# A change to a kernel

A Trainium2 kernel in raw Bass. Each change is traced through the code before it is run; then its result is given, and at the end why.

## The inputs

From the reference program:

~~~python
D_MODEL = 2048
BATCH = 1
SEQ = 256
DEPTH = 1
GRID_W = 64
CTX_LEN = 256
D_MIX = D_MODEL
D_ATTN = D_MIX // 2
D_RWKV = D_MIX - D_ATTN
HEAD_DIM = 64
N_HEADS_A = D_ATTN // HEAD_DIM
N_KV_HEADS = 4
GQA_GROUP = N_HEADS_A // N_KV_HEADS
WINDOW = 128
BLOCK = 128
BAND = BLOCK + 2 * WINDOW
ROPE_BASE = 10000.0
RWKV_HEAD = 64
N_HEADS_R = D_RWKV // RWKV_HEAD
D_DECAY_LORA = max(32, int(round(1.8 * D_RWKV ** 0.5 / 32)) * 32)
D_AAA_LORA = max(32, int(round(1.8 * D_RWKV ** 0.5 / 32)) * 32)
D_GATE_LORA = max(32, int(round(0.6 * D_RWKV ** 0.8 / 32)) * 32)
D_FF = -(-(8 * D_MODEL) // (3 * 256)) * 256
NORM_EPS = 1e-6
LNX_EPS = 64e-5
MASK_VALUE = -1e30
ATTN_SPLITS = (D_ATTN, N_KV_HEADS * HEAD_DIM, N_KV_HEADS * HEAD_DIM)
RWKV_SPLITS = (D_RWKV, D_RWKV, D_RWKV, D_DECAY_LORA, D_DECAY_LORA, D_AAA_LORA, D_AAA_LORA, D_GATE_LORA)
D_IN_ATTN = sum(ATTN_SPLITS)
D_IN_RWKV = sum(RWKV_SPLITS)
D_IN = D_IN_ATTN + D_IN_RWKV
F32 = jnp.float32
DEPTH_2 = 2
def setup_inputs(seed=0):
    out = dict(first_inputs(seed))
    for name, value in second_inputs(seed + 1).items():
        if name != "x":
            out[name + "_2"] = value
    return out
def setup_inputs(seed=0):
    import zlib
    import numpy as np
    out = dict(_drawn_inputs(seed))
    spreads = {}
    factors = {'attn_sink': 8.0,
     'k_a': 4.019,
     'lnx_g': 7.203,
     'lnx_b': 8.0,
     'norm_b_2': 8.0,
     'mem_norm_g_2': 8.0,
     'kv_norm_g_2': 8.0,
     'final_norm_g_2': 2.727}
    for name, (base, spread) in spreads.items():
        noise = np.random.default_rng([zlib.crc32(name.encode()), seed]).standard_normal(out[name].shape)
        drawn = base * np.exp(spread * noise) if base else spread * noise
        out[name] = jnp.asarray(drawn.astype(out[name].dtype))
    for name, factor in factors.items():
        out[name] = (out[name] * factor).astype(out[name].dtype)
    return out
~~~

## The kernel

This version passes the check below. Parts that the changes do not touch are left out, as marked.

~~~python
import itertools
from collections import Counter
from contextlib import ExitStack
import numpy as np
import concourse.bass as bass
from concourse import mybir
F32 = mybir.dt.float32
F32R = mybir.dt.float32r
ALU = mybir.AluOpType
ACT = mybir.ActivationFunctionType
AX = mybir.AxisListType
MUL, ADD, SUB, MAX = ALU.mult, ALU.add, ALU.subtract, ALU.max
T = 256
# ... lines 14 to 55 left out
    for kg, before in enumerate(BESIDE_NORM):
# ... lines 57 to 121 left out
def rest(g):
# ... lines 123 to 153 left out
        self.key, self.banks, self.wide, self.n = key, banks, wide, None
# ... lines 155 to 157 left out
class Program:
# ... lines 159 to 161 left out
        self.A, self.io, self.out, self.sems, self.table = mem.__getitem__, io, out, sems, table
# ... lines 163 to 165 left out
        self.ps = self.A("ps")
        self.names()
    def sig(self, name, key, by=1):
        self.count[name] += by
        if self.live:
            assert self.table[name, key] == self.count[name], (name, key)
        else:
            assert (name, key) not in self.table, (name, key)
            self.table[name, key] = self.count[name]
        return self.sems[name]
    def wait_ge(self, name, key):
        if not self.live:
            return
        v = self.table[name, key]
        if v > self.seen.get(name, 0):
            self.seen[name] = v
            self.e.wait_ge(self.sems[name], v)
    def own(self):
# ... lines 184 to 202 left out
    def pair(self, b):
        return self.ps[:, b:b + 2, :].rearrange("p b n -> p (b n)")
    def cst(self, name, n):
        o = COLS[name]
        return self.cs[:, o:o + n]
    def names(self):
        A = self.A
        self.cs = A("const")
        self.ident, self.ones, self.blk = self.cst("ident", 128), self.cst("ones", 128), self.cst("blk", 128)
# ... lines 212 to 230 left out
        self.wdad = wk[:, 6144:7168].rearrange("p (c n) -> p c n", c=2)
# ... lines 232 to 239 left out
        self.parts = [wk[:, 7168 + 256 * i:7424 + 256 * i] for i in range(2)]
        self.sink = self.cst("sink", 16)
        self.yT = self.mix[:, 8:16, :]
        self.rwc = A("rwc")
        self.joint = {n: A(n).rearrange("p (x c n) -> p x c n", x=2, c=8) for n in
                      ("T1", "R", "U", "Z")}
        for n in ("lw", "t", "u", "Pinv"):
            self.joint[n] = A(n).rearrange("p (c x n) -> p x c n", c=8, x=2)
        self.PP = A("PP").rearrange("p (x c n) -> p x c n", x=2, c=8)
        self.sets = []
        for p in range(2):
            q = {n: A(n + str(p)).rearrange("p (x c n) -> p x c n", x=2, c=8) for n in
                 ("ar", "AKA", "Xt", "X", "BT")}
            for n in ("btok", "ktok", "vtok"):
                q[n] = A(n + str(p)).rearrange("p (c s n) -> p c s n", c=8, s=2)
# ... lines 255 to 260 stand in the diff
        self.wide = [A("ob")[:, i, :] for i in range(2)]
        self.w2 = [wk[:, 512 * i:512 * i + 512].rearrange("p (c n) -> p c n", c=2) for i in range(10)]
        self.gate_sum = wk[:, 5120:5632].rearrange("p (c n) -> p c n", c=2)
# ... lines 264 to 273 left out
        modulation, memory = self.ada_all(), self.memory_kv()
# ... lines 275 to 358 left out
        before = None
# ... lines 360 to 415 left out
        at = T * (R % 2) if R >= 10 else 0
# ... lines 417 to 433 left out
        for b, at in enumerate(job.banks):
# ... lines 435 to 437 left out
        for at, kg in enumerate(kgs):
# ... lines 439 to 460 left out
    def dense(self):
        self.ada_active = True
        last = []
# ... lines 464 to 478 left out
    def nothing(self, *a):
# ... lines 480 to 483 left out
    ev_shift2 = ev_kA = ev_vA = ev_q = rotate_q = ev_r = ev_gd = ev_mem = ev_x = glu_gate = swiglu = nothing
    reload_x = reload_x2 = begin_retention = begin_dilated = end = nothing
# ... lines 486 to 488 left out
    def take(self):
        self.pairs_taken += 1
        return 2 * (self.pairs_taken % 2)
# ... lines 492 to 497 stand in the diff
    def prepare(self, n):
        self.pre_lw(n, self.take())
        yield
        self.pre_ab(n, self.take())
        yield
        self.pre_decay(n, self.take())
        yield
        self.pre_kd(n)
        yield
        self.pre_kh(n)
        yield
        self.pre_v(n, self.take())
        yield
        self.pre_k(n, self.take())
# ... lines 512 to 530 stand in the diff
        k = self.take()
        self.adv_av(n, k)
        yield
        self.adv_r(n, k)
        yield
        self.adv_u(n, self.take())
# ... lines 537 to 616 left out
    bonus_begin = bonus_a = bonus_k = bonus_v = nothing
    def key_norms(self):
        yield from range(10)
    def key_scales(self):
        yield from range(8)
    def out_mean(self, p):
# ... lines 623 to 629 stand in the diff
        self.m2 += 1
        return m, self.then_rotate(self.gemm(name, nt, range(4), self.halved(kind, acts), "v2" if finish[:3] == "rot" else "v",
                                             lambda j: self.finish(finish, j, m)))
    def then_rotate(self, g):
        for i, _ in enumerate(g):
# ... lines 635 to 666 left out
        for tiles, after in groups:
# ... lines 668 to 677 left out
        before = None
        for tiles, after in groups:
# ... lines 680 to 757 left out
def fc(ap):
    return ap.rearrange("p (c n) -> p c n", c=8)
# ... lines 760 to 766 left out
HALF = (slice(0, 64), slice(64, 128))
class Tensor(Program):
# ... lines 769 to 914 left out
    def key_norms(self):
# ... lines 916 to 919 left out
        for c in range(8):
            self.wait_ge("kk_s", ("sq", c))
# ... lines 922 to 926 left out
    def key_scales(self):
        squares = self.A("sq")
        for c in range(8):
            self.bank(c % 2, "kk_v", ("kk", c))
            self.wait_ge("kk_s", ("wide", c))
# ... lines 932 to 935 left out
    def bonus_a(self, c, k):
        aup = self.A("aup")
# ... lines 938 to 943 left out
    def bonus_v(self, c, k):
# ... lines 945 to 953 left out
        self.e.matmul(self.ps[:, k + 1, 0:256], self.blk, self.rk[:, c % 4, :], start=True, stop=True).then_inc(self.sig("out_mm", (c, "rk")), 1)
    def two_banks(self, k, name, key):
        self.bank(k, name, key)
        self.bank(k + 1, name, key)
        return self.ps[:, k:k + 2, :].rearrange("p x (c n) -> p x c n", c=8)
    def pre_lw(self, n, k):
        wup, wd = self.A("wup"), self.A("lora")[:, 0, 64 * n:64 * n + 64]
        self.wait_ge("kk_s", "lora")
        self.wait_ge("ld_rwkv", 3)
        self.two_banks(k, "pre_v", (n, "lw1"))
        for j in range(2):
            for h in HALF:
# ... lines 966 to 985 stand in the diff
                for d, h in enumerate(HALF):
                    m = self.e.matmul(o[h, s, c, :], lhs(r, s, d, c), rhs(r, s, d, c), start=True, stop=True)
        m.then_inc(self.sig(name, key), 1)
    def turned(self, k, src, key):
        for c in range(8):
            at = 128 * (c % 4)
            m = self.e.transpose(self.ps[:, k + c // 4, at:at + 128], src[:, 128 * c:128 * c + 128], self.ident)
        m.then_inc(self.sig("pre_mm", key), 1)
    def pre_v(self, n, k):
        for c in range(4):
            self.wait_ge("ev_v", (("w_v", c, 0), 1))
        self.wait_ge("pre_s", (n, "vb"))
        self.two_banks(k, "pre_s", (n, "vt"))
        self.turned(k, self.A("lw"), (n, "v"))
    def pre_k(self, n, k):
        self.two_banks(k, "pre_s", (n, "kt"))
        self.wait_ge("pre_v", (n, "kh"))
        self.turned(k, self.A("t"), (n, "k"))
    def pre_b(self, n, k):
        self.two_banks(k, "pre_s", (n, "btok"))
        self.wait_ge("pre_v", (n, "bh"))
        self.turned(k, self.A("u"), (n, "b"))
    def pre_bt(self, n, k):
        bh, ar = self.joint["u"], self.sets[n % 2]["ar"]
        o = self.two_banks(k, "pre_v", (n, "BT"))
        self.wait_ge("pre_v", (n, "ar1"))
        self.by_feature(o, lambda r, s, d, c: bh[r, d, c, :], lambda r, s, d, c: ar[r, d, c, :], "pre_mm", (n, "bt"))
    def pre_x(self, n, k):
        bh, ar = self.joint["u"], self.sets[n % 2]["ar"]
        o = self.two_banks(k, "pre_v", (n, "X1"))
        self.by_feature(o, lambda r, s, d, c: ar[r, d, c, :], lambda r, s, d, c: bh[r, d, c, :], "pre_mm", (n, "x"))
    def pre_ak(self, n, k):
# ... lines 1018 to 1037 stand in the diff
                    m = self.e.matmul(o[r, d, a, :], q["BT"][h, s, 2 * a + t, :], q["X"][h, s, 2 * a + t, :], start=True, stop=True)
        m.then_inc(self.sig("inv_mm", (n, lv, s, "T1")), 1)
    def inv_x(self, n, lv, s):
        q, T1, o = self.sets[n % 2], self.joint["T1"], self.x_bank(s).rearrange("p t (a n) -> p t a n", a=4)
        self.wait_ge("inv_v", (n, lv, s, "T1"))
        for a in range(4):
            for t, r in enumerate(HALF):
                for d, h in enumerate(HALF):
# ... lines 1046 to 1056 left out
            at = 128 * (a % 2)
            m = self.e.transpose(o[:, a // 2, at:at + 128], X[:, 128 * a:128 * a + 128], self.ident)
        m.then_inc(self.sig("inv_mm", (n, lv, s, "Xt")), 1)
# ... lines 1060 to 1066 stand in the diff
                for d, h in enumerate(HALF):
                    m = self.e.matmul(o[HALF[c % 2], d, 4 * s + c // 2, :], q["AKA"][h, s, c, :], q["vtok"][h, c, s, :],
                                      start=s == 0 and c < 2, stop=n == 0, skip_group_check=True)
        if n == 0:
            m.then_inc(self.sig("adv_mm", (n, "R")), 1)
    def adv_r(self, n, k):
        q, Z, o = self.sets[n % 2], self.joint["Z"], self.r_out
# ... lines 1074 to 1086 left out
    def adv_u(self, n, k):
        q, R = self.sets[n % 2], self.joint["R"]
# ... lines 1089 to 1097 left out
        m.then_inc(self.sig("adv_mm", (n, "U")), 1)
# ... lines 1099 to 1110 left out
    def solved(self, h, s, c):
        return self.joint["U"][h, c % 2, 4 * s + c // 2, :]
    def adv_z(self, n, k):
        o = self.two_banks(k, "adv_v", (n, "z1" if n else "z"))
        self.wait_ge("pre_s", (n, "kt"))
        self.by_token(o, self.tokens_of(n, "ktok"), self.tokens_of(n, "vtok"), True, False)
        self.wait_ge("pre_s", (n, "btok"))
        self.wait_ge("adv_s", (n, "U"))
        self.by_token(o, self.tokens_of(n, "btok"), self.solved, False, True).then_inc(self.sig("adv_mm", (n, "Z")), 1)
# ... lines 1120 to 1126 stand in the diff
                    m = self.e.matmul(o[r, d, c, :], Z[r, d, c, :], q["arr"][r, d, c, :], start=c == 0, stop=False, skip_group_check=True)
        m.then_inc(self.sig("adv_mm", (n, "YZ")), 1)
# ... lines 1129 to 1135 stand in the diff
    def out_mean(self, p):
        y = self.yT[:, 2 * p:2 * p + 2, :].rearrange("p c n -> p (c n)")
        self.wait_fence(self.f1)
        self.bank(4 + p, "out_s", (p, "rt"))
        self.e.matmul(self.X(p), self.blk, y, start=True, stop=True).then_inc(self.sig("out_mm", (p, "m")), 1)
        yield
        self.wait_ge("out_s", (p, "sq"))
        self.e.matmul(self.X(p), self.blk, self.wide[p % 2], start=True, stop=True).then_inc(self.sig("out_mm", (p, "v")), 1)
# ... lines 1144 to 1237 left out
        at = lambda m: self.ring[m % len(self.ring)]
# ... lines 1239 to 1271 left out
class Scalar(Program):
    own_sem, end_sem = "own_s", "end_s"
    def act(self, out, in_, func, **kw):
        return self.e.activation(out, in_, func, **kw)
# ... lines 1276 to 1298 left out
        return self.act(out, in_, ACT.Sqrt, scale=scale, bias=self.cst("eps", 2)[:, i:i + 1])
# ... lines 1300 to 1339 left out
    def ev_shift2(self, job, dst, c, f):
        self.wait_ge("mm", job.n)
        self.wait_ge("gain_v", "ts")
        for fb in range(2):
            self.act(dst[:, c + fb, :], self.G(job.banks[fb]), ACT.Copy,
                     scale=self.ts_rem[:, f + fb:f + fb + 1]).then_inc(self.sig("own_part", (job.key, fb)), 1)
# ... lines 1346 to 1365 left out
    def ev_r(self, job, n):
        self.wait_ge("mm", job.n)
        self.wait_fence(self.hb_free)
        for fb in range(2):
            f = 2 * n + fb
            self.act(self.rT[:, f, :], self.G(job.banks[0])[:, 256 * fb:256 * fb + 256], ACT.Copy,
                     scale=self.ts_rem[:, f:f + 1]).then_inc(self.sig("own_part", (job.key, fb)), 1)
    def ev_gd(self, job):
        self.wait_ge("mm", job.n)
        self.wait_ge("ada_end", BY_PE[-1])
        for fb in range(2):
            self.act(self.gd[:, fb, :], self.G(job.banks[0])[:, 256 * fb:256 * fb + 256], ACT.Copy,
                     scale=self.ts_rem[:, 26 + fb:27 + fb]).then_inc(self.sig("own_part", (job.key, fb)), 1)
        for fb in range(2):
            self.wait_ge("ev_v", (job.key, fb - 1))
            self.act(self.gd[:, fb, :], self.gd[:, fb, :], ACT.Tanh, scale=0.5).then_inc(self.sig("own_part", (job.key, "t", fb)), 1)
    def attn(self):
        def context(j):
# ... lines 1384 to 1388 left out
            self.act(self.pbuf[j % 2][:, :, 256:512], self.ps[:, 4:6, 256:512], ACT.Copy).then_inc(self.sig("at_s", (j, "c")), 1)
        def soft(j):
            c, p, k = j // 2, self.pbuf[j % 2], 8 * (j % 8)
            self.wait_ge("at_v", (j, "nm"))
            for half in range(2):
                self.act(p[:, half, :], p[:, half, :], ACT.Exp, bias=self.cols[:, k + 2 + half:k + 3 + half],
                         accum_out=self.cols[:, k + 4 + half:k + 5 + half]).then_inc(self.sig("at_s", (j, half, "e")), 1)
            es = self.cols[:, k + 6:k + 8]
            self.wait_ge("at_v", (j, "sink"))
            self.act(es, es, ACT.Exp).then_inc(self.sig("at_s", (j, "es")), 1)
        def transposed(j, half):
            self.wait_ge("at_mm", (j, half, "t"))
            if j >= 2:
                self.wait_ge("at_mm", (j - 2, "o"))
            self.act(self.ptbuf[j % 2][:, half], self.X(2).rearrange("p (b n) -> p b n", b=4), ACT.Copy).then_inc(
                self.sig("at_s", (j, half, "pt")), 1)
        def result(j):
            c, qb = divmod(j, 2)
            if qb:
                self.wait_ge("at_mm", (j, "o"))
                self.act(self.mix[:, c, :], self.X(3)[:, 0:256], ACT.Copy).then_inc(self.sig("at_s", (c, "out")), 1)
# ... lines 1410 to 1426 left out
    def rwkv_load(self):
        self.wait_ge("mod_v", LATE - 1)
        self.e.dma_start(self.A("aup"), self.io["a_up"]).then_inc(self.sig("ld_rwkv", 0, 16), 16)
        self.wait_ge("at_mm", (15, "o"))
        self.wait_ge("at_v", (15, "mask"))
        self.wait_ge("rope_v", (9, "add"))
        for i, (dst, name) in enumerate((("rwc", "rwkv_c"), ("wup", "w_up"), ("w0r", "w0"))):
            self.e.dma_start(self.A(dst), self.io[name]).then_inc(self.sig("ld_rwkv", i + 1, 16), 16)
    def rwkv_lora(self):
        self.wait_ge("ev_v", (("w_wa", 0, 0), 1))
        self.wait_ge("mod_v", LATE - 1)
        f, b = (self.wdad[h].rearrange("p l (o n) -> p l o n", o=2) for h in HALF)
# ... lines 1439 to 1446 stand in the diff
        self.wait_fence(self.hb_free)
        for c in range(8):
            if c >= 2:
                self.wait_ge("kk_mm", c - 2)
            self.act(self.A("sq2")[:, c % 2, :], self.kT[:, c, :], ACT.Square, scale=self.cst("k_k", 8)[:, c:c + 1]).then_inc(self.sig("kk_s", ("sq", c)), 1)
# ... lines 1452 to 1456 left out
        self.act(flat, flat, ACT.Sqrt).then_inc(self.sig("kk_s", "rt"), 1)
        yield
    def key_scales(self):
        inverse = self.A("inv")
        self.wait_ge("mm", self.used["HA"])
        for c in range(8):
            self.wait_ge("kk_v", "rc")
            self.act(self.A("sq")[:, c, :].rearrange("p (b h n) -> p b h n", b=4, h=2),
                     inverse[:, :, c, :].unsqueeze(3).to_broadcast([128, 4, 2, 64]), ACT.Copy).then_inc(self.sig("kk_s", ("wide", c)), 1)
            yield
    def bonus_begin(self):
        self.wait_ge("pre_mm", (7, "lw"))
# ... lines 1469 to 1471 left out
        self.wait_ge("pre_mm", (7, "ab"))
        self.wait_ge("pre_v", (7, "arr1"))
        self.wait_ge("inv_mm", (6, 5, 1, "T1"))
    def bonus_a(self, c, k):
# ... lines 1476 to 1478 left out
        for d in range(2):
            at = 32 + 8 * d + c
            self.act(self.th[:, c % 2, d, :], self.ps[:, k + d, 0:256], ACT.Tanh, bias=self.cols[:, at:at + 1],
                     scale=0.5).then_inc(self.sig("out_s", (c, "th" if d else "th0")), 1)
    def bonus_k(self, c):
        rk = self.rk[:, c % 4, :]
        self.wait_ge("out_v", (c, "rk0"))
        self.act(rk, rk, ACT.Identity, scale=self.cols[:, 16 + c:17 + c], bias=self.cols[:, 24 + c:25 + c]).then_inc(self.sig("out_s", (c, "rk1")), 1)
    def bonus_v(self, c, k):
        self.wait_ge("out_mm", (c, "gate"))
        self.act(self.A(f"gate{c // 4}")[:, c % 4, :], self.ps[:, k, 0:256], ACT.Copy).then_inc(self.sig("out_s", (c, "gate")), 1)
# ... lines 1490 to 1494 left out
    def pre_lw(self, n, k):
        lw = self.A("lw")
        self.wait_ge("pre_v", (n, "lw1"))
        self.act(lw, lw, ACT.Tanh, scale=0.5).then_inc(self.sig("pre_s", (n, "lw0")), 1)
        self.wait_ge("pre_s", (n, "lw0"))
        self.act(lw, lw, ACT.Identity, scale=-0.5 * DECAY, bias=self.A("hk")[:, 16:17]).then_inc(self.sig("pre_s", (n, "lw")), 1)
    def pre_ab(self, n, k):
        t = self.A("t")
# ... lines 1503 to 1516 stand in the diff
    def pre_v(self, n, k):
        self.wait_ge("pre_mm", (n, "v"))
        self.wait_done(n)
        self.act(self.A(f"vtok{n % 2}"), self.pair(k), ACT.Copy).then_inc(self.sig("pre_s", (n, "vt")), 1)
    def pre_k(self, n, k):
        self.wait_ge("pre_mm", (n, "k"))
        self.act(self.A(f"ktok{n % 2}"), self.pair(k), ACT.Copy).then_inc(self.sig("pre_s", (n, "kt")), 1)
    def pre_b(self, n, k):
        self.wait_ge("pre_mm", (n, "b"))
        self.act(self.A(f"btok{n % 2}"), self.pair(k), ACT.Copy).then_inc(self.sig("pre_s", (n, "btok")), 1)
    def inv_xt(self, n, lv, s):
# ... lines 1528 to 1531 left out
        self.act(Xt.rearrange("p (b m) -> p b m", b=2), self.inv_bank(s), ACT.Copy).then_inc(self.sig("inv_s", (n, lv, s)), 1)
    def adv_r(self, n, k):
        self.wait_ge("adv_mm", (n, "R"))
        if n:
            self.wait_ge("adv_mm", (n - 1, "U"))
        self.act(self.A("R"), self.pair(k), ACT.Copy).then_inc(self.sig("adv_s", (n, "R")), 1)
    def adv_u(self, n, k):
        self.wait_ge("adv_mm", (n, "U"))
        if n:
            self.wait_ge("adv_mm", self.last_adv(n - 1))
        self.act(self.A("U"), self.pair(k), ACT.Copy).then_inc(self.sig("adv_s", (n, "U")), 1)
    def adv_y(self, n, k):
        if n < 6:
            self.wait_ge("adv_mm", (n, "Y"))
            for d, tx in enumerate(self.tokens(n, 4)):
                self.act(self.yT[:, :, tx], fc(self.ps[:, k + d, :]), ACT.Copy).then_inc(self.sig("adv_s", (n, "y" if d else "y0")), 1)
# ... lines 1548 to 1564 left out
    def split_mix(self, key, dst, c, n, src):
# ... lines 1566 to 1569 left out
        else:
            for last in self.used_before.values():
                self.wait_ge("mm", last)
# ... lines 1573 to 1584 left out
    def ev_x(self, job, n, gate, r):
# ... lines 1586 to 1591 left out
        if r == 4:
            for c in range(2):
                at = 2 * n + c
                self.act(self.work4[4 + n % 3][:, 2 + c, :], self.xt[:, at, :], ACT.Square,
                         scale=self.cst("final1", 16)[:, at:at + 1]).then_inc(self.sig("sq_s", (5, n) if c else (5, n, 0)), 1)
# ... lines 1597 to 1626 left out
        at = 8 * lay + n
# ... lines 1628 to 1705 left out
class Vector(Program):
    own_sem, end_sem = "own_v", "end_v"
    def tt(self, out, a, b, op):
        return self.e.tensor_tensor(out, a, b, op)
# ... lines 1710 to 1805 left out
        for t, at in ((0, 0), (1, 16)):
# ... lines 1807 to 1852 left out
    def attn(self):
        negative = self.gs[:, 16:32]
        def scores(j):
# ... lines 1856 to 1862 left out
            self.wait_ge("at_v", (j, "mask"))
# ... lines 1864 to 1868 left out
        def soft(j):
# ... lines 1870 to 1876 left out
            for half in range(2):
                self.ts1(p[:, half, :], p[:, half, :], rs[:, half:half + 1], None, MUL).then_inc(self.sig("at_v", (j, half, "p")), 1)
# ... lines 1879 to 1893 left out
    def rwkv_begin(self):
# ... lines 1895 to 1897 left out
        self.e.memset(self.PP[:, :, :, 0], 1.0).then_inc(self.own(), 1)
        self.e.memset(hk[:, 16:17], -0.5 * DECAY).then_inc(self.own(), 1)
        kac = self.cst("k_a", 8)
        self.ts1(cols[:, 16:24], kac, 0.5, None, MUL).then_inc(self.own(), 1)
        for d in range(2):
            self.ts1(hk[:, 0:16].rearrange("p (c x) -> p x c", x=2)[:, d], kac, 0.5, None, MUL).then_inc(self.own(), 1)
        self.ts1(cols[:, 24:32], kac, -1.0, 2.0, MUL, ADD).then_inc(self.own(), 1)
        self.ts1(cols[:, 32:48], self.cst("a0", 16), 0.5, None, MUL).then_inc(self.own(), 1)
    def key_norms(self):
# ... lines 1907 to 1911 left out
        self.wait_ge("kk_s", "rt")
        self.e.reciprocal(inverse, inverse).then_inc(self.sig("kk_v", "rc"), 1)
        yield
    def key_scales(self):
        for c in range(8):
            self.wait_ge("kk_mm", ("in", c))
            self.stt(self.A("kk")[:, c, :], self.kT[:, c, :], self.cst("k_k", 8)[:, c:c + 1], self.G(c % 2), MUL, MUL).then_inc(
                self.sig("kk_v", ("kk", c)), 1)
# ... lines 1920 to 1929 stand in the diff
        return self.rwc[:, at:at + 64].unsqueeze(1).to_broadcast([128, n, 64])
    def wait_done(self, n):
        if n >= 2:
            self.wait_ge("adv_mm", self.last_adv(n - 2))
    def pre_lw(self, n, k):
# ... lines 1935 to 1938 left out
        self.wait_ge("pre_mm", (n, "lw"))
        if n:
            self.wait_ge("pre_mm", (n - 1, "v"))
        self.tt(self.A("lw"), self.pair(k), self.A("w0r"), ADD).then_inc(self.sig("pre_v", (n, "lw1")), 1)
    def pre_ab(self, n, k):
# ... lines 1944 to 1950 stand in the diff
        for d in range(2):
            self.stt(u[:, d], t[:, d], 1.0, kk[:, :, tk[d]], ADD, MUL).then_inc(self.sig("pre_v", (n, f"u{d}")), 1)
    def pre_kd(self, n):
        t, t16, tk = self.joint["t"], fc16(self.A("t")), self.tokens(n)
# ... lines 1955 to 1959 left out
    def pre_kh(self, n):
        t, u, Pinv = self.A("t"), self.A("u"), self.A("Pinv")
        self.wait_ge("pre_v", (n, "kd1"))
        self.wait_ge("pre_s", (n, "Pinv"))
        self.tt(t, t, Pinv, MUL).then_inc(self.sig("pre_v", (n, "kh")), 1)
        self.stt(u, u, -0.5, Pinv, MUL, MUL).then_inc(self.sig("pre_v", (n, "bh")), 1)
    def pre_v(self, n, k):
        ar, kk, tk = self.sets[n % 2]["ar"], self.A("kk"), self.tokens(n)
        self.wait_ge("pre_s", (n, "PP"))
        self.wait_done(n)
        for d in range(2):
            self.tt(ar[:, d], self.PP[:, d, :, 0:64], kk[:, :, tk[d]], MUL).then_inc(self.sig("pre_v", (n, f"ar{d}")), 1)
        if n >= 2:
            self.wait_ge("adv_v", (n - 2, "z"))
        self.e.tensor_copy(self.pcs[n % 2], self.x16(self.PP)[:, :, 64]).then_inc(self.sig("pre_v", (n, "pc")), 1)
    def pre_k(self, n, k):
        if n >= 4:
# ... lines 1977 to 1979 left out
            for d in range(2):
                self.tt(self.sets[n % 2]["arr"][:, d], self.PP[:, d, :, 1:65], self.rT[:, :, tx[d]], MUL).then_inc(self.sig("pre_v", (n, f"arr{d}")), 1)
    def pre_bt(self, n, k):
        self.wait_ge("pre_mm", (n, "bt"))
        self.tt(fc16(self.A(f"BT{n % 2}")), self.bank16(k), self.mask(448, 16), MUL).then_inc(self.sig("pre_v", (n, "BT")), 1)
    def pre_x(self, n, k):
        X = fc16(self.A(f"X{n % 2}"))
        self.wait_ge("pre_mm", (n, "x"))
        if n >= 2:
            self.wait_ge("inv_mm", (n - 2, 5, 1, "Xt"))
        self.tt(X, self.bank16(k), self.mask(0, 16), MUL).then_inc(self.sig("pre_v", (n, "X1")), 1)
        self.wait_ge("pre_v", (n, "X1"))
        self.tt(X, X, self.mask(576, 16), ADD).then_inc(self.sig("pre_v", (n, "X")), 1)
# ... lines 1993 to 2008 stand in the diff
        self.wait_ge("inv_mm", (n, lv, s, "T1"))
        self.tt(T1.rearrange("p (d a n) -> p d a n", d=2, a=4), self.inv_bank(s).rearrange("p d (a n) -> p d a n", a=4),
                mask, MUL).then_inc(self.sig("inv_v", (n, lv, s, "T1")), 1)
# ... lines 2012 to 2015 left out
    def adv_y(self, n, k):
        if n >= 6:
            self.wait_ge("adv_mm", (n, "Y"))
            self.wait_ge("adv_s", (5, "y"))
            for d, tx in enumerate(self.tokens(n, 4)):
                y = self.yT[:, :, tx]
                self.tt(y, y, fc(self.ps[:, k + d, :]), ADD).then_inc(self.sig("adv_v", (n, "y" if d else "y0")), 1)
    def adv_z(self, n, k):
        Z, z16, pc = self.A("Z"), fc16(self.A("Z")), bcol(self.pcs[n % 2], 16, 64)
        self.wait_ge("adv_mm", (n, "Z"))
# ... lines 2026 to 2028 left out
        else:
            self.tt(Z, Z, self.pair(k), ADD).then_inc(self.sig("adv_v", (n, "z1")), 1)
# ... lines 2031 to 2046 left out
    def bonus_v(self, c, k):
        self.wait_ge("out_mm", (c, "rk"))
        self.tt(self.rT[:, c, :], self.ps[:, k + 1, 0:256], self.vT[:, c, 256:512], MUL).then_inc(self.sig("out_v", (c, "bonus")), 1)
# ... lines 2050 to 2060 left out
    def out_rest(self, c):
        y = self.yT[:, c, :]
        self.wait_ge("out_v", (c // 2, "rs"))
        self.stt(y, y, self.cst("lnx_g", 8)[:, c:c + 1], self.A("mu")[:, 256 * c:256 * c + 256], MUL, MUL).then_inc(self.sig("out_v", (c, "y1")), 1)
# ... lines 2065 to 2075 left out
    def ev_x(self, job, n, gate, r):
# ... lines 2077 to 2080 left out
        if job.wide:
            parts = [(fb, self.G(job.banks[fb])[:, T * low:T * low + T], fb if low else ("high", fb)) for low in range(2) for fb in range(2)]
        else:
            parts = [(fb, self.G(job.banks[0])[:, T * fb:T * fb + T], fb - 1) for fb in range(2)]
        for fb, part, key in parts:
# ... lines 2086 to 2093 left out
    def root_of_sums(self, r):
        self.inverse_root(r)
        if r == 4:
            first, second = self.rst
# ... lines 2098 to 2231 left out
    def tt(self, out, a, b, op):
        return self.e.tensor_tensor(out, a, b, op)
# ... lines 2234 to 2292 left out
class Sync(Program):
    def schedule(self):
        A, io = self.A, self.io
        self.e.dma_start(self.cs[:, 0:NCONST], io["consts"]).then_inc(self.sig("ld_const", 0, 16), 16)
# ... lines 2297 to 2325 left out
            self.e.dma_start(self.out[:, c:c + 4, :], self.xt[:, c:c + 4, :]).then_inc(self.sig("st_out", c, 16), 16)
        self.wait_ge("st_out", 12)
        self.wait_ge("st_x", 0)
# ... lines 2329 to 2334 stand in the diff
               ("norm1", 16), ("norm2", 16), ("final1", 16), ("norm_a", 16), ("norm_b", 16), ("mem_g", 16), ("kv_g", 16),
               ("final2", 16), ("ts", 56), ("a0", 16), ("k_k", 8), ("k_a", 8), ("r_k", 8), ("lnx_g", 8), ("lnx_b", 8),
               ("sink", 16), ("sel", 2), ("eps", 2)):
    COLS[_n] = NCONST
    NCONST += _w
def memory(nc, base):
    m = {}
# ... lines 2342 to 2347 stand in the diff
    x, hbh, hbl, hah, hal, mx = 56 * K, 72 * K, 88 * K, 104 * K, 120 * K, 136 * K
    at("x", x, [16, T])
# ... lines 2350 to 2352 left out
    for i, n in enumerate(("hbh", "hbl", "hah", "hal")):
        m[n] = m["halves"][:, i, :, :]
    at("mix", mx, [24, T])
    c = 160 * K
# ... lines 2357 to 2359 left out
    at("gs", c + 5024, [32])
    at("tsr", c + 5152, [28])
# ... lines 2362 to 2368 stand in the diff
    at("tm", c + 2048, [4, T])
    c += 6144
    at("work", c, [7680])
    at("vT", c, [8, 512])
    wk = c
    at("kk", hah, [8, 512])
    at("ch", hah + 8 * K, [2048])
    at("hal32", hal, [4096])
    at("hbl32", hbl, [4096])
    at("hb_r", hbh, [8, T])
    at("hb_q", hbh + 8192, [8, T])
    for i, n in enumerate(("Xt1", "btok1", "lw", "Pinv", "X1", "BT1", "ktok1", "AKA1", "ar1", "vtok1", "T1", "R", "U", "Z")):
        at(n, 4 * i * K, [1024])
    for i, n in enumerate(("t", "u", "ar0", "X0")):
        at(n, hal + 4 * i * K, [1024])
    for i, n in enumerate(("vtok0", "btok0")):
        at(n, hbh + 8 * K + 4 * i * K, [1024])
    for i, n in enumerate(("BT0", "Xt0", "ktok0", "AKA0")):
        at(n, hbl + 4 * i * K, [1024])
    at("aup", mx + 16 * K, [1024])
    at("lora", mx + 20 * K, [2, 512])
    at("wup", wk + 16 * K, [1024])
    at("w0r", wk + 20 * K, [1024])
    at("PP", c - 6144, [1040])
    at("hk", c - 6144 + 4160, [17])
    at("sq", hal, [8, 512])
    at("sq2", mx + 8 * K, [2, 512])
    at("inv", c - 6144, [4, 8, 2])
    at("gate0", mx + 20 * K, [4, T])
# ... lines 2398 to 2404 left out
def bass_program(nc, io, out):
    with ExitStack() as ctx:
# ... lines 2407 to 2409 left out
        mem["ps"] = ctx.enter_context(nc.psum_tensor("ps", [128, 8, 512], F32))[:]
# ... lines 2411 to 2419 left out
def tables():
# ... lines 2421 to 2451 left out
    parts = []
    for qb in range(2):
        for dil in (1, 4, 16):
            dist = (128 * qb + p)[:, None] - np.arange(128 * (qb + 1))[None, :]
            ok = (dist >= 0) & (dist % dil == 0) & (dist // dil <= 128)
            parts.append(np.where(ok, 0.0, NEG).astype(f))
# ... lines 2458 to 2464 stand in the diff
    return np.asarray(v).reshape(-1, 128).T
def tiled(w, width=256):
# ... lines 2467 to 2517 left out
~~~

## The check

Each version is built for the chip and then run in the instruction-level simulator with its race detector on. The run must end, and the outputs must be finite and agree with the reference within bounds. A version can fail by a data race, a semaphore race, a deadlock, NaN or inf, wrong values, a read of memory that it has not written, or a refusal by the build. The simulator fills memory that was never written with NaN and refuses most reads of bytes that still belong to an earlier tile. The race detector takes semaphore waits and drains, with what follows from them, as order. Queue order serves between TensorE's matmuls and transposes, except in the row-tile case below; on another engine it does not order a compute instruction's write after an earlier compute instruction's read, whatever the distance. It also counts as data races, when nothing orders them, two engines on one PSUM bank and 32-partition quadrant, reads included; two matmuls from different row tiles of one tiling mode into one bank and quadrant; and two Pool instructions in which different Q7 cores both read or both write the same 16 partitions, the cores being counted from each operand's start partition. A wait on an engine's compute instruction covers its earlier compute instructions. Most reads of SBUF or PSUM bytes last written under another tensor's name are refused, padding included.

## Change 1, to the kernel above

~~~diff
--- before.py
+++ after.py
@@ -255,6 +255,7 @@
             for n, v in (("arr", A("kk")), ("AKAr", self.kT), ("BTr", self.vT)):
                 q[n] = v[:, :, 128 * p:128 * p + 128].rearrange("p c (x n) -> p x c n", x=2)
             self.sets.append(q)
+        self.diag = [self.wdad[:, 0, :], A("lora")[:, 1, :]]
         self.pcs = [self.cols[:, 48 * p:48 * p + 16] for p in range(2)]
         self.th = A("BT0").rearrange("p (i d n) -> p i d n", i=2, d=2)
         self.rk = A("X0").rearrange("p (i n) -> p i n", i=4)
@@ -492,6 +493,8 @@
     pairs_taken = 0
     def chunks(self, n):
         return n, 3 - n if n < 4 else 11 - n
+    def own_blocks(self, i):
+        return self.diag[i]
     def tokens(self, n, first=0):
         f, b = (64 * (ck - first) for ck in self.chunks(n))
         return slice(f, f + 64), slice(b + 63, b - 1 if b else None, -1)
@@ -512,19 +515,24 @@
         yield
         self.pre_b(n, self.take())
         yield
-        self.pre_bt(n, self.take())
-        yield
-        self.pre_x(n, self.take())
-        yield
-        self.pre_ak(n, self.take())
-        yield
-        if n >= 4:
-            self.pre_btr(n, self.take())
-            yield
-            self.pre_akr(n, self.take())
-            yield
+        if n < 4:
+            self.pre_bt(n, self.take())
+            yield
+            self.pre_x(n, self.take())
+            yield
+            self.pre_ak(n, self.take())
+            yield
+        else:
+            for half in range(2):
+                self.pre_bt2(n, half, self.take())
+                yield
+            self.pre_x(n, self.take())
+            yield
+            for half in range(2):
+                self.pre_ak2(n, half, self.take())
+                yield
     def last_pre(self, n):
-        return (n, "akr" if n >= 4 else "ak")
+        return (n, "ak21" if n >= 4 else "ak")
     def last_adv(self, n):
         return (n, "Z" if n < 7 else "Y")
     def advance(self, n):
@@ -623,7 +631,7 @@
         yield from range(3)
     rwkv_lora = rwkv_load = rwkv_begin = out_begin = split_mix = nothing
     out_rest = no_steps
-    pre_lw = pre_ab = pre_decay = pre_v = pre_kd = pre_kh = pre_k = pre_b = pre_bt = pre_x = pre_xt = pre_ak = pre_btr = pre_akr = nothing
+    pre_lw = pre_ab = pre_decay = pre_v = pre_kd = pre_kh = pre_k = pre_b = pre_bt = pre_x = pre_xt = pre_ak = pre_bt2 = pre_ak2 = nothing
     adv_av = adv_r = adv_u = adv_z = adv_yz = adv_y = inv_t1 = inv_x = inv_xt = nothing
     def tile(self, name, nt, kind, acts, finish):
         m = self.m2
@@ -966,20 +974,18 @@
                 m = self.e.matmul(self.ps[h, k + j, :], wd[h, :], wup[h, 512 * j:512 * j + 512], start=True, stop=True)
         m.then_inc(self.sig("pre_mm", (n, "lw")), 1)
     def pre_ab(self, n, k):
-        aup, ad = self.A("aup"), self.A("lora")[:, 1, 64 * n:64 * n + 64]
-        o = self.two_banks(k, "pre_v", (n, "ab1"))
+        aup, ad = self.A("aup"), self.own_blocks(n // 4)[:, 128 * (n % 4):128 * (n % 4) + 128]
+        self.two_banks(k, "pre_v", (n, "ab1"))
+        self.by_blocks(k, aup, ad, (n, "ab"))
+    def by_blocks(self, k, lhs, rhs, key):
         for c in range(8):
-            for d, h in enumerate(HALF):
-                m = self.e.matmul(o[:, d, c, :], aup[h, 128 * c:128 * c + 128], ad[h, :], start=True, stop=True)
-        m.then_inc(self.sig("pre_mm", (n, "ab")), 1)
+            at = 128 * (c % 4)
+            m = self.e.matmul(self.ps[:, k + c // 4, at:at + 128], lhs[:, 128 * c:128 * c + 128], rhs, start=True, stop=True)
+        m.then_inc(self.sig("pre_mm", key), 1)
     def pre_decay(self, n, k):
-        lw, tri = self.A("lw"), self.rwc[:, 640:704]
-        o = self.two_banks(k, "pre_s", (n, "PP"))
+        self.two_banks(k, "pre_s", (n, "PP"))
         self.wait_ge("pre_s", (n, "lw"))
-        for c in range(8):
-            for d, h in enumerate(HALF):
-                m = self.e.matmul(o[:, d, c, :], lw[h, 128 * c:128 * c + 128], tri[h, :], start=True, stop=True)
-        m.then_inc(self.sig("pre_mm", (n, "L")), 1)
+        self.by_blocks(k, self.A("lw"), self.rwc[:, 640:768], (n, "L"))
     def by_feature(self, o, lhs, rhs, name, key):
         for c in range(8):
             for s, r in enumerate(HALF):
@@ -1018,20 +1024,29 @@
         kh, ar = self.joint["t"], self.sets[n % 2]["ar"]
         o = self.two_banks(k, "pre_v", (n, "AKA"))
         self.by_feature(o, lambda r, s, d, c: kh[r, d, c, :], lambda r, s, d, c: ar[r, d, c, :], "pre_mm", (n, "ak"))
-    def pre_btr(self, n, k):
-        bh, arr = self.joint["u"], self.sets[n % 2]["arr"]
-        o = self.two_banks(k, "pre_v", (n, "BTr"))
+    def both_ar(self, n, r, d, c):
+        a, b = sorted((AR_AT[n % 2] + 64 * (8 * d + c), ARR_AT + 512 * c + 128 * (n % 2) + 64 * d))
+        return self.A("all")[r, a:2 * b - a].rearrange("p (x m) -> p x m", x=2)[:, :, 0:64]
+    def two_products(self, n, half, k, lhs, key):
+        o = self.ps[:, k:k + 2, :].rearrange("p s (c m) -> p s c m", c=4)
+        for c in range(4 * half, 4 * half + 4):
+            for s, r in enumerate(HALF):
+                for d, h in enumerate(HALF):
+                    m = self.e.matmul(o[h, s, c % 4, :], lhs[r, d, c, :], self.both_ar(n, r, d, c), start=True, stop=True)
+        m.then_inc(self.sig("pre_mm", key), 1)
+    def pre_bt2(self, n, half, k):
+        self.two_banks(k, "pre_v", (n, f"bt2{half}"))
+        self.wait_ge("pre_v", (n, "ar1"))
         self.wait_ge("pre_v", (n, "arr1"))
-        self.by_feature(o, lambda r, s, d, c: bh[r, d, c, :], lambda r, s, d, c: arr[r, d, c, :], "pre_mm", (n, "btr"))
-    def pre_akr(self, n, k):
-        kh, arr = self.joint["t"], self.sets[n % 2]["arr"]
-        o = self.two_banks(k, "pre_v", (n, "AKAr"))
-        self.by_feature(o, lambda r, s, d, c: kh[r, d, c, :], lambda r, s, d, c: arr[r, d, c, :], "pre_mm", (n, "akr"))
+        self.two_products(n, half, k, self.joint["u"], (n, f"bt2{half}"))
+    def pre_ak2(self, n, half, k):
+        self.two_banks(k, "pre_v", (n, f"ak2{half}"))
+        self.two_products(n, half, k, self.joint["t"], (n, f"ak2{half}"))
     def inv_t1(self, n, lv, s):
         q, o = self.sets[n % 2], self.inv_bank(s).rearrange("p d (a n) -> p d a n", a=4)
         self.wait_ge("inv_s", (n, lv - 1, s))
         if lv == 1:
-            self.wait_ge("pre_v", (n, "BT"))
+            self.wait_ge("pre_v", (n, "BT" if n < 4 else "bt21"))
         for a in range(4):
             for t, r in enumerate(HALF):
                 for d, h in enumerate(HALF):
@@ -1060,7 +1075,7 @@
     def adv_av(self, n, k):
         q = self.sets[n % 2]
         self.r_out = o = self.two_banks(k, "adv_s", (n, "R"))
-        self.wait_ge("pre_v", (n, "AKA"))
+        self.wait_ge("pre_v", (n, "AKA" if n < 4 else "ak21"))
         self.wait_ge("pre_s", (n, "vt"))
         for s in range(2):
             for c in range(8):
@@ -1120,7 +1135,6 @@
     def adv_yz(self, n, k):
         q, Z = self.sets[n % 2], self.joint["Z"]
         self.y_out = o = self.two_banks(k, "adv_s" if n < 6 else "adv_v", (n, "y"))
-        self.wait_ge("pre_v", (n, "arr1"))
         for c in range(8):
             for d in range(2):
                 for r in HALF:
@@ -1129,7 +1143,6 @@
     def adv_y(self, n, k):
         o = self.y_out
         self.wait_ge("adv_mm", (n, "YZ"))
-        self.wait_ge("pre_v", (n, "AKAr"))
         self.by_token(o, self.tokens_of(n, "vtok"), self.pairs_of(n, "AKAr"), False, False)
         self.wait_ge("adv_s", (n, "U"))
         self.by_token(o, self.solved, self.pairs_of(n, "BTr"), False, True).then_inc(self.sig("adv_mm", (n, "Y")), 1)
@@ -1439,8 +1452,13 @@
         to_f, to_b = (self.A("lora")[h].rearrange("p l (o n) -> p l o n", o=2) for h in HALF)
         self.act(to_f[:, 0], f[:, 0], ACT.Tanh).then_inc(self.sig("kk_s", "lora0"), 1)
         self.act(to_b[:, 0], b[:, 0, :, ::-1], ACT.Tanh).then_inc(self.sig("kk_s", "lora1"), 1)
-        self.act(to_f[:, 1], f[:, 1], ACT.Copy).then_inc(self.sig("kk_s", "lora2"), 1)
-        self.act(to_b[:, 1], b[:, 1, :, ::-1], ACT.Copy).then_inc(self.sig("kk_s", "lora"), 1)
+        self.wait_ge("kk_s", "lora1")
+        for i in range(2):
+            a, to = self.wdad[:, 1, 256 * i:256 * i + 256], self.own_blocks(i).rearrange("p (k x n) -> p x k n", k=4, x=2)
+            for x in range(2):
+                v = (a[:, ::-1] if x else a).rearrange("p (k n) -> p k n", k=4)
+                self.act(to[:, x], v, ACT.Copy, scale=self.blk[:, 64 * x:64 * x + 1]).then_inc(
+                    self.sig("kk_s", "lora" if i and x else f"lora{2 + 2 * i + x}"), 1)
     def rwkv_begin(self):
         self.wait_fence(self.f0)
     def key_norms(self):
@@ -1503,14 +1521,14 @@
         self.wait_ge("pre_v", (n, "ab1"))
         self.act(t, t, ACT.Tanh, scale=0.5).then_inc(self.sig("pre_s", (n, "t")), 1)
     def pre_decay(self, n, k):
-        L = self.ps[:, k:k + 2, :].rearrange("p x (c n) -> p x c n", c=8)
+        L = self.ps[:, k:k + 2, :].rearrange("p b (c x n) -> p (b c) x n", c=4, x=2)
         self.wait_ge("pre_mm", (n, "L"))
         if n:
             self.wait_ge("pre_v", (n - 1, "bh"))
-        self.act(self.joint["Pinv"], L, ACT.Exp, scale=-1.0).then_inc(self.sig("pre_s", (n, "Pinv")), 1)
+        self.act(self.A("Pinv"), self.pair(k), ACT.Exp, scale=-1.0).then_inc(self.sig("pre_s", (n, "Pinv")), 1)
         if n:
             self.wait_ge("pre_v", (n - 1, "arr1" if n > 4 else "pc"))
-        self.act(self.PP[:, :, :, 1:65], L, ACT.Exp).then_inc(self.sig("pre_s", (n, "PP")), 1)
+        self.act(self.PP.rearrange("p x c n -> p c x n")[:, :, :, 1:65], L, ACT.Exp).then_inc(self.sig("pre_s", (n, "PP")), 1)
         v = self.joint["lw"]
         self.act(v[:, 0], self.vT[:, :, 64 * n:64 * n + 64], ACT.Copy).then_inc(self.sig("pre_s", (n, "vf")), 1)
         self.act(v[:, 1], self.vT[:, :, self.tokens(n)[1]], ACT.Copy).then_inc(self.sig("pre_s", (n, "vb")), 1)
@@ -1920,10 +1938,8 @@
             yield
     def x16(self, v):
         return v.rearrange("p x c n -> p (x c) n")
-    def bank_pairs(self, k):
-        return self.ps[:, k:k + 2, :].rearrange("p x (c n) -> p x c n", c=8)
     def per_feature(self, v):
-        return v.rearrange("p (x c) -> p x c", x=2).unsqueeze(3).to_broadcast([128, 2, 8, 64])
+        return v.rearrange("p (x c) -> p c x", x=2).unsqueeze(3).to_broadcast([128, 8, 2, 64])
     def bank16(self, k):
         return self.pair(k).rearrange("p (c n) -> p c n", c=16)
     def mask(self, at, n):
@@ -1944,7 +1960,8 @@
         self.wait_ge("pre_mm", (n, "ab"))
         if n:
             self.wait_ge("pre_mm", self.last_pre(n - 1))
-        self.tt(self.joint["t"], self.bank_pairs(k), self.per_feature(self.cst("a0", 16)), ADD).then_inc(self.sig("pre_v", (n, "ab1")), 1)
+        self.tt(self.A("t").rearrange("p (c x n) -> p c x n", c=8, x=2), self.pair(k).rearrange("p (c x n) -> p c x n", c=8, x=2),
+                self.per_feature(self.cst("a0", 16)), ADD).then_inc(self.sig("pre_v", (n, "ab1")), 1)
     def pre_decay(self, n, k):
         t, u, kk, tk = self.joint["t"], self.joint["u"], self.A("kk"), self.tokens(n)
         self.wait_ge("pre_s", (n, "t"))
@@ -1993,16 +2010,19 @@
     def pre_ak(self, n, k):
         self.wait_ge("pre_mm", (n, "ak"))
         self.tt(fc16(self.A(f"AKA{n % 2}")), self.bank16(k), self.mask(448, 16), MUL).then_inc(self.sig("pre_v", (n, "AKA")), 1)
-    def pre_btr(self, n, k):
-        self.wait_ge("pre_mm", (n, "btr"))
-        for s in range(2):
-            self.tt(self.sets[n % 2]["BTr"][:, s], fc(self.ps[:, k + s, :]), self.mask(512, 8), MUL).then_inc(
-                self.sig("pre_v", (n, "BTr" if s else "BTr0")), 1)
-    def pre_akr(self, n, k):
-        self.wait_ge("pre_mm", (n, "akr"))
-        for s in range(2):
-            self.tt(self.sets[n % 2]["AKAr"][:, s], fc(self.ps[:, k + s, :]), self.mask(512, 8), MUL).then_inc(
-                self.sig("pre_v", (n, "AKAr" if s else "AKAr0")), 1)
+    def two_masked(self, n, half, k, own, rest, key):
+        o = self.ps[:, k:k + 2, :].rearrange("p s (c x m) -> p x s c m", c=4, x=2)
+        first = AR_AT[n % 2] > ARR_AT
+        q, cs = self.sets[n % 2], slice(4 * half, 4 * half + 4)
+        self.wait_ge("pre_mm", (n, f"{key}{half}"))
+        for name, at, x in ((own, 448, first), (rest, 512, not first)):
+            mask = self.rwc[:, at:at + 64].unsqueeze(1).unsqueeze(1).to_broadcast([128, 2, 4, 64])
+            last = self.tt(q[name][:, :, cs, :], o[:, int(x)], mask, MUL)
+            last.then_inc(self.sig("pre_v", (n, f"{key}{half}" if name == rest else f"{key}{half}a")), 1)
+    def pre_bt2(self, n, half, k):
+        self.two_masked(n, half, k, "BT", "BTr", "bt2")
+    def pre_ak2(self, n, half, k):
+        self.two_masked(n, half, k, "AKA", "AKAr", "ak2")
     def inv_t1(self, n, lv, s):
         T1 = self.A("T1")[:, 512 * s:512 * s + 512]
         mask = self.rwc[:, 64 * lv:64 * lv + 64].unsqueeze(1).unsqueeze(1).to_broadcast([128, 2, 4, 64])
@@ -2329,6 +2349,8 @@
 SHIFTED = (1, 2, 3)
 RST_READ = {2: ("n_tmp", (0, 15)), 3: ("n_tmp", (1, 15)), 4: ("n_tmp", (2, 15)), 6: ("fin_v", (0, 15)), 7: ("n_tmp", (4, 15))}
 ROT_SCALE = {"rot_q": 1.0, "rot_k": 128 ** -0.5}
+AR_AT = (128 * 256, 32 * 256)
+ARR_AT = 104 * 256
 COLS = {}
 NCONST = 0
 for _n, _w in (("ident", 128), ("ones", 128), ("blk", 128), ("rot32", 128), ("rot128", 128), ("c", 32), ("ada_b", 96),
@@ -2342,6 +2364,7 @@
     def at(name, off, shape, dt=F32):
         m[name] = nc.alloc_sbuf_tensor_at(name, [128, *shape], dt, offset=base + off)[:]
     K = 1024
+    at("all", 0, [53200])
     at("raw", 0, [NRAW, 1024])
     at("whl", 24 * K, [2, NW, 1024], F32R)
     m["wh"], m["wl"] = m["whl"][:, 0], m["whl"][:, 1]
@@ -2362,7 +2385,7 @@
     at("cols", c + 5280, [64])
     c += 5664
     at("phc", c, [1536])
-    at("rwc", c, [704])
+    at("rwc", c, [768])
     at("sc16", c + 4096, [512])
     c += 6144
     at("rst", c, [2, T])
@@ -2458,7 +2481,8 @@
     c["dil_c"] = np.concatenate(parts, 1)
     i, j = (p % 64)[:, None], np.arange(64)[None, :]
     parts = [(i // (2 * n) == j // (2 * n)) & (i // n % 2 == 1) & (j // n % 2 == 0) for n in (1, 2, 4, 8, 16, 32)]
-    parts += [(i // 2 == j // 2) & (j % 2 == 1) & (i % 2 == 0), j > i, j >= i, i == j, i <= j]
+    parts += [(i // 2 == j // 2) & (j % 2 == 1) & (i % 2 == 0), j > i, j >= i, i == j]
+    parts += [(i <= j) & (p[:, None] < 64), (i <= j) & (p[:, None] >= 64)]
     c["rwkv_c"] = np.concatenate([x.astype(f) for x in parts], 1)
     return c
 def columns(v):
~~~

### Trace

1. Hunks in order.
- a. `self.diag`: `wdad[:, 0, :]` and `lora[:, 1, :]`, 512 floats each; `own_blocks(i)` returns them.
- b. `prepare`: for n ≥ 4, `pre_bt2`×2, `pre_x`, `pre_ak2`×2 replace bt, x, ak, btr, akr; `last_pre` becomes "ak21".
- c. The `nothing` list gains `pre_bt2`, `pre_ak2`.
- d. Tensor `pre_ab`, `pre_decay` go through `by_blocks`: K=128, N=128, banks k, k+1.
- e. `both_ar`, `two_products`: moving operand read through `A("all")`.
- f. `inv_t1`, `adv_av` wait on "bt21", "ak21"; `adv_yz`, `adv_y` lose one wait each.
- g. Scalar `rwkv_lora` writes the diagonal blocks.
- h. Scalar `pre_decay`, Vector `pre_ab`, `per_feature`: (c x n) layout.
- i. Vector `two_masked` writes BT/BTr and AKA/AKAr.
- j. `AR_AT`, `ARR_AT`, tensor "all" [128, 53200], `rwc` 768 wide, two triangle tables.

2. Space. "all" takes 53200 × 4 = 212800 bytes from `base`. The layout: 160 K = 163840; +5664 = 169504; +6144 = 175648; +6144 = 181792; `work` 7680 × 4 = 30720 gives 212512, if the omitted lines do not move `c`. "all" ends 288 bytes past that. The Trainium skill, "SBUF — State Buffer", gives 224 KiB active, 229376 bytes, less 16 KiB of scratch, about 208 KiB. With `base` at 16384 the end is 229184, a little inside. `base` is set in lines left out. `rwc` is 3072 bytes, below `sc16` at +4096.

3. Keys. Vector signals "bt20a", "bt20", "bt21a", "bt21" and the ak2 forms; TensorE signals ("pre_mm", (n, "bt20")) through (n, "ak21"). Every new wait names one of these. In `rwkv_lora` the keys are lora2, lora3, lora4 and, for i = x = 1, "lora": all distinct, and "lora" is last. `take()` alternates between pairs 0 and 2, and each new step calls `two_banks` as the old ones did.

4. Hunk g. Does the write into `wdad[:, 0]` overtake the Tanh reads of `f[:, 0]`, `b[:, 0]`? `self.wait_ge("kk_s", "lora1")` stands between, and covers lora0. The reads are of `wdad[:, 1]`, bytes apart from both destinations. `blk[:, 0:1]` is 1 on partitions below 64 and `blk[:, 64:65]` 1 on the rest, if `blk` is the block-diagonal its name and use suggest; its table is left out. Each i writes x = 0, 1 over k = 0..3, so all 512 columns on all 128 partitions are written.
Index: backward chunk of n = 1 is 2; reversed block k = 1 holds tokens 191..128, chunk 2 reversed. For n = 5 it is 6; i = 1, k = 1 holds 256+191..256+128, chunk 6. Both agree with `tokens`.

5. Does anything overwrite `wdad` before n = 3? `wk + 6144` floats is byte wk + 24 K. `wup` is at wk+16 K..20 K, `w0r` at 20 K..24 K, `vT` at 0..16 K, `parts` from float 7168. None touches floats 6144..6656. It is written and read under the name `work`. TensorE is ordered by `wait_ge("kk_s", "lora")` in `pre_lw`, which precedes `pre_ab`.

6. `by_blocks`. For c = 0: bank k, columns 0..128; c = 5: bank k+1, 128..256; c = 7: bank k+1, 384..512. Output column 128c + 64x + n is the sum over partitions of half x only, the other half multiplying zeros. `pair(k)` is then (c x n), the layout of `t` and `Pinv`. All matmuls use the full rows, so no row tiles meet. Each has `start=True` and nothing accumulates. `rwc[:, 640:768]`: ten parts of 64 precede the two new ones, 640 in all. `PP` as "p c x n" matches `L` as (b c) x n, [8, 2, 64]. `a0` is (x c), viewed c x. The values agree with the old form.

7. `two_products`, banks. Bank index s equals the row half r, so rows 0..63 write bank k and rows 64..127 bank k+1, as in `by_feature`: different row tiles never share a bank. Output `o[h, s, c % 4, :]` is 128 columns on 64 partitions.

8. `both_ar`, addresses in floats. `ar0` lies at hal + 8 K = 128 K, float 32768; `ar1` is index 8 of its list, 32 K, float 8192; `kk` at 104 K, float 26624. All match the constants.
- n = 4, d = 0, c = 0: a = 26624 (arr), b = 32768 (ar); slice end 38912.
- n = 4, d = 1, c = 0: a = 26688, b = 33280; end 39872.
- n = 5, d = 0, c = 0: a = 8192 (ar), b = 26752; end 45312.
- n = 5, d = 0, c = 7: a = 8640, b = 30336; end 52032, the largest, below 53200.
The largest step is 21696 elements, under the 32768 at which the 16-bit step field fails ("SBUF — State Buffer"). `first` is True for even n: ar is x = 1, arr x = 0, as the sort gives. For odd n the reverse holds. Masks 448 (j > i) and 512 (j ≥ i) go to the same products as before.

9. Who writes those bytes under the name "all"? Vector `pre_v` writes `ar[:, d]`, a view of `A("ar0")` or `A("ar1")`. Vector `pre_k` writes `self.sets[n % 2]["arr"][:, d]`, a view of `A("kk")`. `A("all")` occurs only in `both_ar`, as a read; `at` creates it with its own `alloc_sbuf_tensor_at("all", ...)`. No printed line writes it. At n = 4, `pre_bt2(4, 0)`, the first matmul reads floats 26624..26688, last written as `kk`, and 32768..32832, last written as `ar0`. The waits on "ar1" and "arr1" order the read after the writes but do not change the name. The other aliases differ: `arr` is written and read through `kk`, and `ar0` through `ar0`. The check refuses a matmul's read of bytes last written under another tensor's name, so this matmul is refused on every schedule.

10. Removed waits. `adv_yz` lost "arr1": TensorE waited on it in `pre_bt2(n)`, ahead of the inverse and advance of n. `adv_y` lost "AKAr": `adv_av` waits on "ak21", the last Vector write of the preparation, which covers BTr and AKAr of both halves.

11. `two_masked`, neighbours. BT, AKA, BTr and AKAr of set n % 2 were read by chunk n−2; Vector's `wait_done(n)` in `pre_v` precedes these writes. BTr lands in `vT` columns 0..256, read by Scalar for n < 4 only; Vector waited on ("pre_s", (n, "PP")), which covers those. Both instructions read the banks from one engine, one PSUM input each, and the signal rides on the second. Vector `pre_ab(n+1)` rewrites `t` after ("pre_mm", (n, "ak21")), the last reader, and `u` follows it.

12. Weighing. No race, deadlock or wrong index was found in steps 3 to 8, 10 and 11. A build refusal would come first if `base` left "all" without room, but the sum fits narrowly under the stated budget and `base` is not printed. The read through "all" in step 9 is certain once chunk 4 is prepared. The forecast is a refused read of bytes held under another tensor's name, at the first matmul of `pre_bt2(4, 0)`.

Verdict before the run: it reads memory that it has not written, or goes out of bounds (chance of passing: 7 in 100).

### Result

The version read memory that it had not written, or went out of bounds.

~~~text
RuntimeError: Attempt to read data for sbuf tensor all_49 (id: 6) accessed memory that's potentially conflicting with
  - kk_70 (line 2365, 
~~~

## Trying a fix

Step 9 found this fault. The message's sbuf tensor all_49 is the view that `both_ar` reads, and kk_70, allocated at line 2365, is the name under which `pre_k` wrote `arr`. The message is cut after kk_70. Both halves of the operand, `ar` included, must be written and read under one name.

~~~diff
--- before.py
+++ after.py
@@ -253,5 +253,7 @@
             for n in ("btok", "ktok", "vtok"):
                 q[n] = A(n + str(p)).rearrange("p (c s n) -> p c s n", c=8, s=2)
-            for n, v in (("arr", A("kk")), ("AKAr", self.kT), ("BTr", self.vT)):
+            q["ar"] = A("all")[:, AR_AT[p]:AR_AT[p] + 1024].rearrange("p (x c n) -> p x c n", x=2, c=8)
+            both = A("all")[:, ARR_AT:ARR_AT + 4096].rearrange("p (c n) -> p c n", c=8)
+            for n, v in (("arr", both), ("AKAr", self.kT), ("BTr", self.vT)):
                 q[n] = v[:, :, 128 * p:128 * p + 128].rearrange("p c (x n) -> p x c n", x=2)
             self.sets.append(q)
~~~

`pre_v` and `pre_k` now write `ar` and `arr` as "all", at the same addresses, and `both_ar`, `pre_x` and `adv_yz` read them so. Later reads of "kk" take columns 256 and up, which keep that name. No space or count changes. The risks are a left-out line that reads "ar0" or "ar1" directly, a check that spans the gaps in a strided read, and a value or race fault in chunks 4 to 7 that the refusal hid. Chance of passing: 70 in 100.

The patched version was refused by the build.

~~~text
DOES NOT COMPILE: (TensorTensor: I-32752)Source Kernel "kernel:"File "kernel.py",line 1729 [INTERNAL_ERROR] [NCC_IBIR228] State buffer allocation failed: total size of tensors that need to be allocated in state buffer to execute I-32752 exceeds state buffer per-partition capacity.
Total accessed bytes per partition: 233352
Tensor details:
PP_104: 4160 Bytes per Partition and total of: 532480 Bytes in SB
kk_70: 16384 Bytes per Partition and total of: 2097152 Bytes in SB
all_49: 212800 Bytes per Partition and total of: 27238400 Bytes in SB
SB partition size: 229376
[cut]
~~~

### A second try, on top of the first

The run shows nothing yet of the refused read: the build stopped first. The first patch's cause is not contradicted, but its space account was too narrow. The refusal adds up the whole tensors that one TensorTensor accesses: PP_104 at 4160 bytes, kk_70 at 16384 and all_49 at 212800, which make 233344 of the 233352 reported, against 229376. They are the operands of the `ar` multiply in `pre_v`, whose output the first patch moved to "all". The tensor need not begin at zero. Its lowest byte used is `ar1` at 32 K, float 8192, and the largest slice end in `both_ar` is 52032, so 43840 floats, 175360 bytes, suffice. `AR_AT` and `ARR_AT` then drop by 32 * 256, and every address and name stays as the first patch intended.

~~~diff
--- before.py
+++ after.py
@@ -2352,6 +2352,6 @@
 RST_READ = {2: ("n_tmp", (0, 15)), 3: ("n_tmp", (1, 15)), 4: ("n_tmp", (2, 15)), 6: ("fin_v", (0, 15)), 7: ("n_tmp", (4, 15))}
 ROT_SCALE = {"rot_q": 1.0, "rot_k": 128 ** -0.5}
-AR_AT = (128 * 256, 32 * 256)
-ARR_AT = 104 * 256
+AR_AT = (96 * 256, 0)
+ARR_AT = 72 * 256
 COLS = {}
 NCONST = 0
@@ -2367,5 +2367,5 @@
         m[name] = nc.alloc_sbuf_tensor_at(name, [128, *shape], dt, offset=base + off)[:]
     K = 1024
-    at("all", 0, [53200])
+    at("all", 32 * K, [43840])
     at("raw", 0, [NRAW, 1024])
     at("whl", 24 * K, [2, NW, 1024], F32R)
~~~

The `pre_v` multiply now totals 195912 bytes, 33464 below the limit, and the matmuls add only small operands. The `arr` multiply in `pre_k` has 49856 bytes left for the tensor behind `rT`; that likely is "hb_r" at 8192, but its line is left out. Both constants keep their order, so `first` is unchanged. A direct read of "ar0" or "ar1" in a left-out line, or a fault in chunks 4 to 7 not yet reached, remains possible. Chance of passing: 71 in 100.

The patched version passed the check.

The pass confirms the shared name and the narrower tensor, but the narrower tensor was not tried without the first patch, and the patched version was not run on a chip. The first forecast's "No space or count changes" is false: the output of the `pre_v` multiply then belonged to a tensor of 212800 bytes instead of one of 4096, and the total exceeded the limit. By the code, instructions, addresses and waits are unchanged, so the patch only quiets the check and gives nothing up. Both forecasts rested on left-out lines for "ar0" and "ar1", and the second also for `rT`.

## Why change 1 failed

The deciding rule comes from the check's statement: most reads of SBUF or PSUM bytes last written under another tensor's name are refused. The change set this off by reading through "all" what other tensors' names had written. Before it, `arr` was written and read through `kk`, and `ar` through `ar0` or `ar1`. By the code only the checker objects: the waits on "ar1" and "arr1" in `pre_bt2` order the read after the writes.

The second refusal has its own rule, from the build's message: the whole sizes of the tensors that one instruction accesses are added up and must fit one partition, whichever bytes it touches. The unpatched change passed the build because "all" met only small operands, in the matmuls. The first patch put it beside `kk` and `PP`. On a chip: not run.

The trace in hindsight. Step 9 decided it, by the right cause.

Step 3's "Every new wait names one of these" is false: the new waits on "lora1" and "ar1" name keys outside its list, though both are signalled elsewhere, so nothing failed by it.

Step 2 rested on the unprinted `base`; the first run reached the simulator, so "all" fits as an allocation. The step weighed only that fit, and the first patch then met the build's total for one instruction. Step 4 assumed the contents of `blk`, and step 5 rested on left-out allocations and the left-out definition of `wk`. The patched version keeps those lines and passes, which supports both for the simulator only. The trace named no second fault, and none in the unpatched change showed. The first message confirms `kk`; the `ar0` half of step 9 is not visible in the cut-off text.

To carry over. When a change adds a tensor that overlays existing allocations so that one operand can span two buffers, find for each byte read through it the name under which that byte was last written. Semaphore waits order the read but do not change the name the checker tracks. The overlay's whole size counts in each instruction that touches it, so check that it fits one partition together with the other tensors of that instruction.
